# A change to a kernel

A Trainium2 kernel in raw Bass. Each change is traced through the code before it is run; then its result is given, and at the end why.

## The inputs

From the reference program:

~~~python
D_MODEL = 1024
BATCH = 1
SEQ = 2048
DEPTH = 1
DEC_BATCH = 8
DEC_SEQ = 1
PAST_LEN = 16384
PAGE_SIZE = 128
MIX_DIM = D_MODEL
CONV_DIM = MIX_DIM // 2
CONV_W = 3
MLSTM_DIM = MIX_DIM - CONV_DIM
MLSTM_HEADS = 4
MLSTM_DQK = MLSTM_DIM // MLSTM_HEADS
MLSTM_DV = MLSTM_DIM // MLSTM_HEADS
MLSTM_CHUNK = 64
N_MEM = 256
X_HEADS = 4
X_HEAD_DIM = D_MODEL // X_HEADS
D_FF = -(-8 * D_MODEL // (3 * 256)) * 256
IN_DIM = 3 * CONV_DIM + 4 * MLSTM_DIM + 2 * MLSTM_HEADS
EPS = 1e-6
kernel_name = 'hymba_conv_mlstm_memxattn_step'
_drawn_inputs = setup_inputs
def setup_inputs(seed: int = 0) -> dict:
    key = jax.random.key(seed)
    ks = jax.random.split(key, 32)
    nrm = jax.random.normal
    f = jnp.float32
    b_in = 0.02 * nrm(ks[10], (DEPTH, IN_DIM), f)
    b_in = b_in.at[:, -MLSTM_HEADS:].add(jnp.linspace(3.0, 6.0, MLSTM_HEADS, dtype=f))
    return {
        'x_prompt': nrm(ks[0], (BATCH, SEQ, D_MODEL), f),
        'x_sample': nrm(ks[1], (DEC_BATCH, DEC_SEQ, D_MODEL), f),
        'mem_prompt': nrm(ks[2], (BATCH, N_MEM, D_MODEL), f),
        'state_conv': nrm(ks[3], (DEPTH, DEC_BATCH, CONV_W - 1, CONV_DIM), f),
        'state_mlstm_C': 0.3 * nrm(ks[4], (DEPTH, DEC_BATCH, MLSTM_HEADS, MLSTM_DV, MLSTM_DQK), f),
        'state_mlstm_n': 0.3 * nrm(ks[5], (DEPTH, DEC_BATCH, MLSTM_HEADS, MLSTM_DQK), f),
        'state_mlstm_m': nrm(ks[6], (DEPTH, DEC_BATCH, MLSTM_HEADS), f),
        'cache_mem_k': nrm(ks[7], (DEPTH, DEC_BATCH, N_MEM, X_HEADS, X_HEAD_DIM), f),
        'cache_mem_v': nrm(ks[8], (DEPTH, DEC_BATCH, N_MEM, X_HEADS, X_HEAD_DIM), f),
        'g_mix': 1.0 + 0.02 * nrm(ks[9], (DEPTH, D_MODEL), f),
        'w_in': nrm(ks[11], (DEPTH, D_MODEL, IN_DIM), f) * D_MODEL ** -0.5,
        'b_in': b_in,
        'conv_w': nrm(ks[12], (DEPTH, CONV_W, CONV_DIM), f) * CONV_W ** -0.5,
        'g_mh': 1.0 + 0.02 * nrm(ks[13], (DEPTH, MLSTM_DIM), f),
        'w_out': nrm(ks[14], (DEPTH, MIX_DIM, D_MODEL), f) * MIX_DIM ** -0.5,
        'g_cross': 1.0 + 0.02 * nrm(ks[15], (DEPTH, D_MODEL), f),
        'g_mem': 1.0 + 0.02 * nrm(ks[16], (DEPTH, D_MODEL), f),
        'w_xq': nrm(ks[17], (DEPTH, D_MODEL, X_HEADS * X_HEAD_DIM), f) * D_MODEL ** -0.5,
        'w_xkv': nrm(ks[18], (DEPTH, D_MODEL, 2 * X_HEADS * X_HEAD_DIM), f) * D_MODEL ** -0.5,
        'w_xo': nrm(ks[19], (DEPTH, X_HEADS * X_HEAD_DIM, D_MODEL), f) * (X_HEADS * X_HEAD_DIM) ** -0.5,
        'g_ffn': 1.0 + 0.02 * nrm(ks[20], (DEPTH, D_MODEL), f),
        'w_gu': nrm(ks[21], (DEPTH, D_MODEL, 2 * D_FF), f) * D_MODEL ** -0.5,
        'w_down': nrm(ks[22], (DEPTH, D_FF, D_MODEL), f) * D_FF ** -0.5,
        'g_final': 1.0 + 0.02 * nrm(ks[23], (D_MODEL,), f),
    }
def setup_inputs(seed=0):
    import zlib
    import numpy as np
    out = dict(_drawn_inputs(seed))
    spreads = {}
    factors = {'g_mh': 8.0, 'g_cross': 8.0, 'g_mem': 2.854, 'g_ffn': 4.813, 'g_final': 2.893}
    for name, (base, spread) in spreads.items():
        noise = np.random.default_rng([zlib.crc32(name.encode()), seed]).standard_normal(out[name].shape)
        drawn = base * np.exp(spread * noise) if base else spread * noise
        out[name] = __import__('jax').numpy.asarray(drawn.astype(out[name].dtype))
    for name, factor in factors.items():
        out[name] = (out[name] * factor).astype(out[name].dtype)
    return out
~~~

## The kernel

This version passes the check below. Parts that the changes do not touch are left out, as marked.

~~~python
from contextlib import ExitStack
import numpy as np
import concourse.bass as bass
from concourse import mybir
F32 = mybir.dt.float32
F32R = mybir.dt.float32r
ALU = mybir.AluOpType
ACT = mybir.ActivationFunctionType
AX = mybir.AxisListType
P = 128
D = 1024
KT = D // P
NDEC = 8
HEADS = 4
HD = HEADS * NDEC
NMEM = 256
MT = NMEM // P
FF = 2816
NF = FF // P
EPS = 1e-6
ROWS = 32
KSCALE = P ** -0.5
XSCALE = 256 ** -0.5
MASKED = -1e30
BLK = [4, 3, 3, 3, 3]
NB = len(BLK)
DM, DO, DX = 1, 2, 4
WM = 512
CHM = 4
DC = BLK[DM] * P
G_MEM = 16
G_KV = 32
NPRE = 32
NMADE = 5
O_GATE = 0
O_SIG = 1
O_HEAD = O_SIG + HEADS
PER_HEAD = 6
O_OUT = O_HEAD + HEADS * PER_HEAD
O_XQ = O_OUT + KT
O_XO = O_XQ + KT
G_BLK = O_XO + KT
G_ALL = G_KV + NB * G_BLK
G_LOW = G_KV + G_BLK
NS = 6
NP = 3
NR = 6
NT = sum(BLK) * P + NDEC
FT0 = [0, 688, 1372]
FW = [688, 684, 684]
FH = [w // 2 for w in FW]
NFB = len(FW)
NH = max(FH)
FFG = [4, 4, 4, 2, 4, 4]
NG = len(FFG)
PRODUCTS = 7
NU = 8
NQ = 4
LOOK = 5
T_B11, T_B21, T_T4, T_B22, T_T1, T_T2, T_T3 = range(7)
OPERAND = [T_B11, T_B21, T_T2, T_T1, T_T3, T_B22, T_T4]
MADE_AT = {T_T1: 1, T_T2: 2, T_T3: 3, T_T4: 4}
LOAD_AT = {T_B11: 0, T_B21: 1, T_B22: 2, T_T4: 3}
UNITS = []
for _b in range(NFB):
    for _gr, _size in enumerate(FFG):
        UNITS += [(_b, _gr, _f, _p) for _f in range(_size) for _p in range(PRODUCTS)]
# ... lines 68 to 74 stand in the diff
    _done += 2 if _f < 0 else 1
    FINISHED.append(_done)
    _pl += pooled(_u)
    _v += not pooled(_u)
    LOW_V.append(_v)
    LOW_P.append(_pl)
    PAIR.append(_pair)
    ENTRY.append(_entry)
    if _f < 0:
        _entry += 1
    elif _p == PRODUCTS - 1:
        _pair += 1
        _entry += 2
ENTRIES = _entry
UNIT_OF = {}
for _u, (_b, _gr, _f, _p) in enumerate(UNITS):
    if _f < 0:
        UNIT_OF[ENTRY[_u]] = (_u, _u)
    elif _p == PRODUCTS - 1:
        UNIT_OF[ENTRY[_u]] = (_u - 6, _u - 1)
        UNIT_OF[ENTRY[_u] + 1] = (_u, _u - 2)
def unit_at(b, gr, f, p):
    n = (PRODUCTS * NF + KT * NG) * b + PRODUCTS * sum(FFG[:gr]) + KT * gr
    return n + (PRODUCTS * f + p if f >= 0 else PRODUCTS * FFG[gr] + p)
V_KEYS, V_CONV, V_SQUARES, V_MIXED, V_QUERIES, V_MAXIMA, V_PROBS = range(1, 8)
A_ROWS, A_NORM, A_HIGH, A_QUERIES, A_EXP = range(1, 6)
PE_ROWS, PE_DEN, PE_SQUARES, PE_SCORES, PE_OUT = range(1, 6)
POOL_NUM, POOL_SCORES, POOL_VALUES = range(1, 4)
C_BIN = 0
C_BK = 32
C_GI = 36
C_CW = 38
C_GMH = 50
C_GMIX, C_GCROSS, C_GMEM, C_GFFN, C_GFIN = 54, 62, 70, 78, 86
C_EPS = 94
NCST = 96
class Steps:
    def __init__(self, eng, sem):
        self.eng, self.sem, self.n = eng, sem, 0
    def __call__(self, ins):
        ins.then_inc(self.sem, 1)
        self.n += 1
    def settle(self):
        self.eng.wait_ge(self.sem, self.n)
def tok(b):
    return BLK[b] * P
def w_mix(b):
    return tok(b) + (NDEC if b == DM else 0)
def w_out(b):
    return tok(b) + (NDEC if b == DO else 0)
def w_x(b):
    return tok(b) + (NDEC if b == DX else 0)
def tok0(b):
    return sum(BLK[:b]) * P
def ch0(b, h=0):
    return HEADS * sum(BLK[:b]) + h * BLK[b]
def gw(b, off):
    return G_KV + b * G_BLK + off
def slot(g):
    return (g + 3) % NS
def r_mix_at(b):
    return 1 + 3 * b if b else 2
def r_col_at(b):
    return 3 + 3 * b
def r_row_at(b):
    return 5 + 3 * b if b < NB - 1 else 4 + 3 * b
def by_scalar(g):
    if g < G_MEM:
        return False
    off = (g - G_KV) % G_BLK
    return O_GATE < off < O_HEAD or (O_HEAD <= off < O_OUT and (off - O_HEAD) % PER_HEAD < 4)
NROW = 4
def attends(g):
    return g >= G_KV and O_XQ <= (g - G_KV) % G_BLK
def raw(g):
    return g < G_LOW
def leaves(g):
    return g < G_MEM or g >= G_KV and not O_XQ <= (g - G_KV) % G_BLK < O_XO
OUT_COUNT, RAW, STORES, LOADS = [], [], [], []
_n, _raw, _stores, _loads = [0, 0], 0, [0] * NS, [0] * NS
# ... lines 155 to 163 left out
def trunk(nc, x_blk, mem_x, w_kv, w_st, w_dec, cst_d, mats_d, st_conv, st_c, st_n, st_m, kd_d, vd_d,
          w_gu, w_dn, y, o_pconv, o_pc, o_pm, o_mk, o_mv, o_sconv, o_sc, o_sn, o_sm, rows_d, drow_d, vrow_d, qrow_d, prow_d, split_d, made_d, x_d, xn_d):
    with ExitStack() as ctx:
# ... lines 167 to 207 left out
            units = fsb("units", [P, NU, 2, 512], F32R)
# ... lines 209 to 214 left out
        def cut(which, n, at=None):
# ... lines 216 to 301 left out
        unit_hi_done, unit_lo_v, unit_lo_p, s_made, product_done = sems("unit_hi_done unit_lo_v unit_lo_p s_made product_done")
# ... lines 303 to 345 left out
        def unit_width(u):
            _, gr, f, _ = UNITS[u]
            return FFG[gr] * P if f < 0 else 512
        def unit_source(u):
            _, gr, f, p = UNITS[u]
# ... lines 351 to 353 left out
            if p == 3:
                return s1w[:, PAIR[u] % 2, :]
# ... lines 356 to 367 left out
        def _(sp):
# ... lines 369 to 471 left out
            def ffn_weights(q):
                if q >= NQ:
                    a, c = UNIT_OF[q - NQ]
                    sp.wait_ge(unit_lo_p, LOW_P[a])
# ... lines 476 to 478 left out
                b, gr, f, p = UNITS[u]
# ... lines 480 to 553 left out
        def _(pool):
# ... lines 555 to 667 left out
            for u in range(len(UNITS)):
                if pooled(u):
                    w = unit_width(u)
                    pool.wait_ge(unit_hi_done, u + 1)
                    pool.tensor_tensor(units[:, u % NU, 1, 0:w], unit_source(u), units[:, u % NU, 0, 0:w].bitcast(F32),
                                       ALU.subtract).then_inc(unit_lo_p, 1)
        @block.tensor
        def _(pe):
# ... lines 676 to 984 left out
            def unit_ready(u):
                pe.wait_ge(unit_hi_done, u + 1)
                if pooled(u):
                    pe.wait_ge(unit_lo_p, LOW_P[u])
# ... lines 989 to 1073 left out
        def _(act):
# ... lines 1075 to 1112 left out
            def unit_high(u):
                if u >= len(UNITS):
                    return
                _, _, f, p = UNITS[u]
# ... lines 1117 to 1121 left out
                else:
                    act.wait_ge(s_made, 4 * PAIR[u] + {3: 1, 4: 2, 2: 3, 5: 4}[p])
# ... lines 1124 to 1442 left out
            for u, (b, gr, f, p) in enumerate(UNITS):
# ... lines 1444 to 1456 left out
        def _(v):
# ... lines 1458 to 1499 left out
            v.wait_ge(r_done, 1)
            v.memset(acc_mix[:], 0.0).then_inc(mix_acc, 1)
            for g in range(G_MEM):
                dst = mem_k if g < KT else vfeat
                v.wait_ge(group_done, g + 1)
                v.tensor_tensor(dst[:, g % KT, :], kv_bank(g)[:, 0:NMEM], r_res[:, 0:NMEM], ALU.mult).then_inc(out_v, 1)
                if 7 <= g < 11:
                    next_sq(0, 2 * (g - 7))
                if g + NS < G_MEM:
                    w_low(g + NS)
                if 7 <= g < 11:
                    next_sq(0, 2 * (g - 7) + 1)
                if g >= KT:
                    v.wait_ge(mem_hi, g - KT + 1)
                    v.tensor_tensor(act_lo[:, g - KT, NMEM:2 * NMEM], mem_k[:, g - KT, :], act_hi[:, g - KT, NMEM:2 * NMEM].bitcast(F32),
                                    ALU.subtract).then_inc(mem_lo, 1)
            for i in range(NPRE):
                if i % 2:
                    pre_made(v, i)
                    after(v, pre_stored[i % NMADE], 16 * (i // NMADE))
                    v.tensor_copy(made[:, i % NMADE, :], gb[:, (G_MEM + i) % NP, :]).then_inc(pre_v, 1)
                if i < KT:
                    v.wait_ge(mem_hi, KT + i + 1)
                    v.tensor_tensor(act_lo[:, i, 0:NMEM], vfeat[:, i, :], act_hi[:, i, 0:NMEM].bitcast(F32),
                                    ALU.subtract).then_inc(mem_lo, 1)
                elif i < 2 * KT:
                    next_scale(0, i - KT)
                elif i < 3 * KT:
                    next_low(0, i - 2 * KT)
            def evac(g, f):
                v.wait_ge(group_done, g + 1)
                f(gb[:, g % NP, :]).then_inc(out_v, 1)
            def dec_den():
                v.wait_ge(dec_pe, PE_DEN)
                st(v.tensor_scalar(dden, tb[:, HD:2 * HD], -1.0, None, ALU.mult))
                st.settle()
                st(v.tensor_tensor(dden, dden, tb[:, HD:2 * HD], ALU.max))
                st.settle()
                st(v.tensor_tensor(dden.rearrange("p (h t) -> p h t", h=HEADS), dden.rearrange("p (h t) -> p h t", h=HEADS),
                                   dbc[:, :, 2 * NDEC:3 * NDEC], ALU.max))
                st.settle()
                st(v.reciprocal(dden, dden))
            def dec_square():
                v.wait_ge(dec_pool, POOL_NUM)
                st.settle()
                st(v.tensor_tensor(dnum, dnum, dden, ALU.mult))
                st.settle()
                v.tensor_tensor(dsq, dnum, dnum, ALU.mult).then_inc(dec_v, 1)
            def dec_conv():
                u = dcout[:, 1].rearrange("p h t -> p (h t)")
                st(v.tensor_tensor(u, dk_c, dk_h, ALU.mult))
                st(v.tensor_copy(dcout[:, 0], dcin[:, 1]))
                st.settle()
                for tap, src in enumerate((dcin[:, 0], dcin[:, 1], dcout[:, 1])):
                    for h in range(HEADS):
                        hs = slice(h * NDEC, (h + 1) * NDEC)
                        if tap == 0:
                            st(v.tensor_scalar(dy[:, hs], src[:, h, :], col(C_CW + 3 * h), None, ALU.mult))
                        else:
                            st(v.scalar_tensor_tensor(out=dy[:, hs], in0=src[:, h, :], scalar=col(C_CW + 3 * h + tap),
                                                      in1=dy[:, hs], op0=ALU.mult, op1=ALU.add))
                    st.settle()
                v.tensor_tensor(dy[:, 0:HD], dy[:, 0:HD], dk_b, ALU.mult).then_inc(dec_v, 1)
            def dec_out():
                v.wait_ge(dec_a, A_NORM)
                st(v.tensor_tensor(dnum, dnum, dsq, ALU.mult))
                st.settle()
                for h in range(HEADS):
                    hs = slice(h * NDEC, (h + 1) * NDEC)
                    a = v.scalar_tensor_tensor(out=dy[:, HD + h * NDEC:HD + (h + 1) * NDEC], in0=dnum[:, hs], scalar=col(C_GMH + h),
                                               in1=dk_o[:, hs], op0=ALU.mult, op1=ALU.mult)
                a.then_inc(dec_v, 1)
            def dec_low():
                v.wait_ge(dec_a, A_HIGH)
                v.tensor_tensor(act_lo[:, :, DC:DC + NDEC], dy.rearrange("p (k t) -> p k t", k=KT),
                                act_hi[:, :, DC:DC + NDEC].bitcast(F32), ALU.subtract).then_inc(dy_lo, 1)
            def weight_sum(j, i):
                u = [n for n in range(len(UNITS)) if PAIR[n] == j and UNITS[n][2] >= 0][0]
                q = ENTRY[u]
                gate, up, s1 = raw_tile(q), raw_tile(q + 1), s1w[:, j % 2, :]
# ... lines 1580 to 1585 stand in the diff
                elif i == 2:
                    v.wait_ge(unit_lo_p, LOW_P[u])
                    v.wait_ge(s_made, 4 * j + 1)
                    a = v.tensor_tensor(gate[:, 0:512], s1, gate[:, 0:512], ALU.subtract)
                else:
                    v.wait_ge(s_made, 4 * j + 3)
                    a = v.tensor_tensor(gate[:, 512:1024], gate[:, 512:1024], gate[:, 0:512], ALU.subtract)
                a.then_inc(s_made, 1)
            def unit_low(u):
                w = unit_width(u)
                v.wait_ge(unit_hi_done, u + 1)
                v.tensor_tensor(units[:, u % NU, 1, 0:w], unit_source(u), units[:, u % NU, 0, 0:w].bitcast(F32),
                                ALU.subtract).then_inc(unit_lo_v, 1)
            def made_operand(b, i):
                n = FH[b]
                if i == 0:
                    v.wait_ge(t_loaded[LOAD_AT[T_B11]], 16 * b + 16)
                    v.wait_ge(t_loaded[LOAD_AT[T_T4]], 16 * b + 16)
                elif i == 1:
                    v.wait_ge(t_loaded[LOAD_AT[T_B22]], 16 * b + 16)
                    v.wait_ge(t_made, 4 * b + 1)
                elif i == 3:
                    v.wait_ge(t_loaded[LOAD_AT[T_B21]], 16 * b + 16)
                    v.wait_ge(t_made, 4 * b + 3)
                t, a, c = ((T_T1, T_T4, T_B11), (T_T2, T_B22, T_T1), (T_T3, T_B22, T_T4), (T_T4, T_B21, T_T2))[i]
                v.tensor_tensor(tf[:, t, 1, :, 0:n], tf[:, a, 1, :, 0:n], tf[:, c, 1, :, 0:n], ALU.subtract).then_inc(t_made, 1)
            def operand_low(b, i):
                n = FH[b]
                t = OPERAND[i]
                v.wait_ge(t_hi, 7 * b + i + 1)
                v.tensor_tensor(tq[:, t, 1, :, 0:n], tf[:, t, 1, :, 0:n], tq[:, t, 0, :, 0:n].bitcast(F32), ALU.subtract).then_inc(t_lo, 1)
            def hidden_low(b, j, f):
                n = FH[b]
                v.wait_ge(ah_hi, j + 1)
                v.tensor_tensor(ah[:, 1, f, :, 0:n], hf[:, :, 0:n], ah[:, 0, f, :, 0:n].bitcast(F32), ALU.subtract).then_inc(ah_lo, 1)
            def scale_x(b):
                wd = w_x(b)
                v.wait_ge(r_done, r_row_at(b))
                v.wait_ge(x_stored, 32 * b + 32 + 16 * (b == DX))
                for k in range(KT):
                    v.scalar_tensor_tensor(out=x[:, k, 0:wd], in0=x[:, k, 0:wd], scalar=col(C_GFFN + k),
                                           in1=r_res[:, 0:wd], op0=ALU.mult, op1=ALU.mult).then_inc(xn_ready, 1)
            def sum_parts(used):
                v.wait_ge(dw_used, used)
                for part in range(4):
                    for half, bank in enumerate((ta[:, 1, :], td)):
                        dst = dwt[0:NDEC, 0, half * 512:half * 512 + 512]
                        src = bank[32 * part:32 * part + NDEC, :]
                        if part == 0:
                            st(v.tensor_copy(dst, src))
                        elif part < 3:
                            st(v.tensor_tensor(dst, src, dst, ALU.add))
                        else:
                            v.tensor_tensor(dst, src, dst, ALU.add).then_inc(dsum4_done, 1)
                    if part < 3:
                        st.settle()
            v.wait_ge(mats_loaded, 16)
            v.wait_ge(dec_loaded, 48)
            for b, CH in enumerate(BLK):
                TOK = tok(b)
                v.wait_ge(r_done, r_mix_at(b))
                v.memset(acc_mix[:], 0.0).then_inc(mix_acc, 1)
                v.wait_ge(mix_lo, b * 8 + 16)
                st(v.memset(d0[:, 0:TOK], 0.0))
                W = w_mix(b)
                g = gw(b, O_GATE)
                v.wait_ge(gates_out, b + 1)
                v.tensor_tensor(fg[:, 0:W], gb[96:96 + ROWS, g % NP, 0:W], gates[32:32 + ROWS, 0:W], ALU.add).then_inc(f_ready, 1)
                v.tensor_tensor(gi[:, 0:W], gb[64:64 + ROWS, g % NP, 0:W], gi[:, 0:W], ALU.add).then_inc(out_v, 1)
                v.wait_ge(ls_done, b + 1)
                read_out(v, g)
                st(v.scalar_tensor_tensor(out=gt1[:, 0:W], in0=fg[:, 0:W], scalar=0.0, in1=gt1[:, 0:W], op0=ALU.min,
                                          op1=ALU.subtract))
                st.settle()
                st(v.tensor_tensor_scan(brow[:, 0:TOK], reset[:, 0:TOK], gt1[:, 0:TOK], 0.0, ALU.mult, ALU.add))
                st.settle()
                st(v.tensor_tensor(a_row[:, 0:TOK], gi[:, 0:TOK], brow[:, 0:TOK], ALU.subtract))
                st(v.tensor_copy(d0[:, P:TOK:P], brow[:, P - 1:TOK - P:P]))
                st.settle()
                st(v.tensor_tensor_scan(row_m[:, 0:TOK], d0[:, 0:TOK], a_row[:, 0:TOK], m_st[:, 0:1], ALU.add, ALU.max))
# ... lines 1666 to 1857 left out
                v.wait_ge(rcol_done, b + 1)
                st.settle()
                for e in range(5, KT if b < NB - 1 else 0):
                    next_sq(b + 1, e)
                def score_bank(p, t):
                    if p == 0:
                        return gb[:, (gw(b, O_XQ) + t) % NP, :] if t < NP else gm[:, :]
                    return (ta[:, 0, :], ta[:, 1, :], td[:, :], tb[:, :])[t]
                def maxima(p, t):
                    if t < CH - 1:
                        v.wait_ge(s_done, ch0(b) // 2 - 2 * b + p * (CH - 1) + t + 1)
                    else:
                        v.wait_ge(group_done, gw(b, O_XQ) + 4 * p + 4)
                    st(v.tensor_reduce(mx[:, t, :, 0], score_bank(p, t).rearrange("p (h m) -> p h m", h=2), AX.X, ALU.max))
                    st.settle()
                    v.tensor_scalar(mx[:, t, :, 1], mx[:, t, :, 0], r_neg[:, t:t + 1], None, ALU.mult).then_inc(mx_done, 1)
                def normalise(p, t):
                    v.wait_ge(exp_done, ch0(b, 2 * p) + 2 * t + 2)
                    st(v.reciprocal(mx[:, t, :, 3], mx[:, t, :, 2]))
                    st.settle()
                    for i in range(2):
                        v.tensor_scalar(prob[:, t, i, :], prob[:, t, i, :], mx[:, t, i, 3:4], None, ALU.mult).then_inc(p_done, 1)
                def prob_low(h):
                    for mt in range(MT):
                        v.wait_ge(o_hi, b * 8 + 2 * h + mt + 1)
                        bank = gm if b == 0 and h < 2 else (gm, tb)[mt]
                        v.tensor_tensor(act_lo[:, 2 * h + mt, 0:TOK], bank[:, 0:TOK],
                                        act_hi[:, 2 * h + mt, 0:TOK].bitcast(F32), ALU.subtract).then_inc(o_lo, 1)
                for p in range(2):
                    maxima(p, 0)
                    for t in range(1, CH):
                        maxima(p, t)
                        normalise(p, t - 1)
                    normalise(p, CH - 1)
                    prob_low(2 * p)
                    prob_low(2 * p + 1)
                if b == DM:
                    v.wait_ge(dbc_loaded, 64)
                    read_out(v, gw(b, O_HEAD + 3 * PER_HEAD + 2))
                    st(v.tensor_tensor(dki.rearrange("p (h t) -> p h t", h=HEADS), dk_k.rearrange("p (h t) -> p h t", h=HEADS),
                                       dbc[:, :, NDEC:2 * NDEC], ALU.mult))
                    st(v.tensor_tensor(dn.rearrange("p (h t) -> p h t", h=HEADS), dn.rearrange("p (h t) -> p h t", h=HEADS),
                                       dbc[:, :, 0:NDEC], ALU.mult))
                    st.settle()
                    st(v.tensor_tensor(dn, dn, dki, ALU.add))
                    st.settle()
                    v.tensor_tensor(dden, dn, dk_q, ALU.mult).then_inc(dec_v, 1)
                W = w_x(b)
                for e in range(4 if b < NB - 1 else 0):
                    next_scale(b + 1, e)
                for e in range(3 if b < NB - 1 else 0):
                    next_low(b + 1, e)
                clear_res(1, W)
                for e in range(KT):
                    res_tile(gw(b, O_XO + e), e, 1, None, W)
                    if b < NB - 1:
                        if e + 4 < KT:
                            next_scale(b + 1, e + 4)
                        if e + 3 < KT:
                            next_low(b + 1, e + 3)
                    if b == DO + 1 and e == 6:
                        v.wait_ge(dec_pe, PE_SCORES)
                        st(v.tensor_reduce(dmx[0:HD, 0:1], tb[0:HD, 0:NMEM], AX.X, ALU.max))
                        st.settle()
                        v.tensor_scalar(dmx[0:HD, 1:2], dmx[0:HD, 0:1], -XSCALE, None, ALU.mult).then_inc(dec_v, 1)
                    if b == NB - 1:
                        if e == 3:
                            v.wait_ge(pt_done, NB * 8)
                            made_operand(0, 0)
                            weight_sum(0, 0)
                            weight_sum(0, 1)
                        if e == 4:
                            made_operand(0, 1)
                            unit_low(1)
                            weight_sum(0, 2)
                        if e == 5:
                            made_operand(0, 2)
                            made_operand(0, 3)
                            weight_sum(0, 3)
                            unit_low(2)
# ... lines 1938 to 1944 stand in the diff
                if b == DO + 1:
                    v.wait_ge(dec_a, A_EXP)
                    st(v.reciprocal(dmx[0:HD, 3:4], dmx[0:HD, 2:3]))
                    st.settle()
                    v.tensor_scalar(pd, pd, dmx[0:HD, 3:4], None, ALU.mult).then_inc(dec_v, 1)
                if b == DM:
                    dec_den()
            def evacuate(b, gr, m):
                n = FH[b]
                v.wait_ge(product_done, FINISHED[unit_at(b, gr, -1, m)])
                if gr == 0 and m == 0:
                    v.wait_ge(xf_loaded, 64 * b + 64)
                for half in range(2):
                    v.tensor_tensor(xf[:, m, half, 0:n], xf[:, m, half, 0:n], down_bank(gr, m, half)[:, 0:n], ALU.add).then_inc(evac_done, 1)
            def square_sum(b, m):
                n = FH[b]
                v.wait_ge(fin_sq, 8 * b + m + 1)
                v.wait_ge(fin_acc, 6 * b + m - 1)
                v.tensor_tensor(accf[:, :, 0:n], accf[:, :, 0:n], sqf[:, :, 0:n], ALU.add).then_inc(fin_acc, 1)
            def final_scale(b, m):
                n = FH[b]
                v.wait_ge(r_done, r_fin_at(b))
                v.scalar_tensor_tensor(out=xf[:, m, :, 0:n], in0=xf[:, m, :, 0:n], scalar=col(C_GFIN + m), in1=rf[:, :, 0:n],
                                       op0=ALU.mult, op1=ALU.mult).then_inc(y_ready, 1)
            def scale_tile(k):
                wd = w_x(NB - 1)
                v.wait_ge(r_done, r_row_at(NB - 1))
                v.wait_ge(x_stored, 32 * NB + 16)
                v.scalar_tensor_tensor(out=x[:, k, 0:wd], in0=x[:, k, 0:wd], scalar=col(C_GFFN + k),
                                       in1=r_res[:, 0:wd], op0=ALU.mult, op1=ALU.mult).then_inc(xn_ready, 1)
            def pair_step(u, b, gr, f, p):
                n = FH[b]
                j = pair_of(b, gr, f)
                gate, low, high = bank_set(gr + f)
                if p == 0 and f:
                    hidden_low(b, j - 1, f - 1)
                if p == 1:
                    v.wait_ge(product_done, FINISHED[u])
                    v.wait_ge(copied, 3 * j + 1)
                    v.tensor_tensor(gf[:, 0, 0:n], low[:, 0:n], sp_1[:, 0:n], ALU.add).then_inc(g_done, 1)
                if p == 4:
                    v.wait_ge(product_done, FINISHED[u])
                    v.wait_ge(copied, 3 * j + 3)
                    v.tensor_tensor(c22[:, 0:n], gate[:, 0:n], sp_5[:, 0:n], ALU.add).then_inc(c22_done, 1)
                if p == 5:
                    v.wait_ge(product_done, FINISHED[u])
                    v.tensor_tensor(gf[:, 1, 0:n], high[:, 0:n], sp_q[:, 0:n], ALU.add).then_inc(g_done, 1)
                if p == 6:
                    v.wait_ge(product_done, FINISHED[u])
                    v.wait_ge(silu_done, 2 * j + 2)
                    v.wait_ge(c22_done, j + 1)
                    v.tensor_tensor(hf[:, 0, 0:n], gate[:, 0:n], ef[:, 0, 0:n], ALU.mult)
                    v.tensor_tensor(hf[:, 1, 0:n], ef[:, 1, 0:n], c22[:, 0:n], ALU.mult).then_inc(h_done, 1)
                if gr == 0 and f in (1, 2) and p % 2 == 0:
                    m = (f - 1) * 4 + p // 2
                    if b:
                        final_scale(b - 1, m)
                    else:
                        scale_tile(m)
            for u, (b, gr, f, p) in enumerate(UNITS):
                if f >= 0:
                    pair_step(u, b, gr, f, p)
                else:
                    if p == 0:
                        hidden_low(b, pair_of(b, gr, FFG[gr] - 1), FFG[gr] - 1)
                    evacuate(b, gr, p)
                    if gr == NG - 1:
                        if 2 <= p:
                            square_sum(b, p - 1)
                        if b < NFB - 1:
                            for i in {4: (0, 1), 5: (2, 3)}.get(p, ()):
                                made_operand(b + 1, i)
                            for i in {6: (0, 1), 7: (2, 3)}.get(p, ()):
                                operand_low(b + 1, i)
                if gr == 0 and f == 0 and p < 3:
                    operand_low(b, p + 4)
                for ahead, i in ((6, 0), (5, 1), (4, 2), (2, 3)):
                    if u + ahead < len(UNITS) and UNITS[u + ahead][2] >= 0 and UNITS[u + ahead][3] == 0:
                        weight_sum(PAIR[u + ahead], i)
                if u + LOOK - 1 < len(UNITS) and not pooled(u + LOOK - 1):
                    unit_low(u + LOOK - 1)
# ... lines 2026 to 2132 left out
~~~

## The check

Each version is built for the chip and then run in the instruction-level simulator with its race detector on. The run must end, and the outputs must be finite and agree with the reference within bounds. A version can fail by a data race, a semaphore race, a deadlock, NaN or inf, wrong values, a read of memory that it has not written, or a refusal by the build. The simulator fills memory that was never written with NaN and refuses most reads of bytes that still belong to an earlier tile.

## Change 1, to the kernel above

~~~diff
--- before.py
+++ after.py
@@ -68,7 +68,7 @@
         UNITS += [(_b, _gr, -1, _m) for _m in range(KT)]
 def pooled(u):
     _, _, f, p = UNITS[u]
-    return f < 0 or p in (0, 6)
+    return f < 0 or p in (0, 3, 6)
 FINISHED, LOW_V, LOW_P, PAIR, ENTRY = [], [], [], [], []
 _done, _v, _pl, _pair, _entry = 0, 0, 0, 0, 0
 for _u, (_b, _gr, _f, _p) in enumerate(UNITS):
@@ -1580,6 +1580,8 @@
                 if i == 0:
                     raw_ready(v, q)
                     raw_ready(v, q + 1)
+                    if j > 1:
+                        v.wait_ge(unit_lo_p, LOW_P[[n for n in range(len(UNITS)) if PAIR[n] == j - 2 and UNITS[n][3] == 3 and UNITS[n][2] >= 0][0]])
                     a = v.tensor_tensor(s1, up[:, 0:512], up[:, 512:1024], ALU.add)
                 elif i == 1:
                     a = v.tensor_tensor(up[:, 0:512], gate[:, 0:512], up[:, 0:512], ALU.subtract)
@@ -1938,7 +1940,8 @@
                         if e == 6:
                             operand_low(0, 0)
                             operand_low(0, 1)
-                            unit_low(3)
+                            if not pooled(3):
+                                unit_low(3)
                         if e == 7:
                             operand_low(0, 2)
                             operand_low(0, 3)
~~~

### Trace

1. Hunks in order.
- `pooled`: units with `p == 3` move from the Vector engine to the Pool engine. This touches `LOW_V`, `LOW_P`, `FINISHED`'s neighbouring tables, `unit_lo_v`, `unit_lo_p`, `unit_ready`, and both low loops.
- `weight_sum`, `i == 0`: for `j > 1`, a wait on `unit_lo_p` before `s1w[:, j % 2, :]` is written.
- Prologue, `e == 6`: `unit_low(3)` is skipped when unit 3 is pooled.

2. Counts. The tables use `_pl += pooled(_u)` and `_v += not pooled(_u)`, so they follow the new predicate. First trips: `LOW_P` is 1 at unit 0, 2 at unit 3, 3 at unit 6, 4 at unit 7, 5 at unit 10. `LOW_V` is 1, 2, 2, 3, 4, 4 over units 1 to 6. Pool walks `for u in range(len(UNITS))` with `if pooled(u)` and increments once each, so it reaches exactly `LOW_P[u]` after unit u.

3. Is any p = 3 unit made low twice or never? On Vector, the main loop calls `unit_low(u + LOOK - 1)`, first index 4, only if not pooled. The prologue makes 1 and 2, and formerly 3. Unit 3 is now skipped there and Pool does it. A missed guard would have over-counted `unit_lo_v`; the third hunk closes that.

4. Who writes what Pool now reads? `unit_source` for p = 3 is `s1w[:, PAIR[u] % 2, :]`, written by `v.tensor_tensor(s1, ...)` with `a.then_inc(s_made, 1)`. Scalar waits `s_made >= 4 * PAIR[u] + 1` for p = 3 before its high part, then Pool waits `unit_hi_done >= u + 1`. The chain is Vector, Scalar, Pool through completion increments, so the sum has landed. The other operand is that high part itself.

5. Does the next write of `s1w` overtake Pool's read? Pair 2 begins at unit 14. At u = 8, `weight_sum(2, 0)` waits `LOW_P[3]` = 2, which is Pool's completion of pair 0's p = 3 read. The comprehension filters `UNITS[n][2] >= 0`, so down units sharing a `PAIR` value are excluded. Pairs 0 and 1 write fresh halves. Scalar's read precedes Pool's through `unit_hi_done`. Vector's own read of `s1` in `i == 2` is complete before `i == 3` passes `s_made >= 4 * j + 3`. Covered by the added wait, and already by the older `unit_lo_p` wait of pair j - 1's `i == 2`.

6. Can that wait deadlock? For pair 2, at u = 8, it needs unit 3, and for the last pair 65 (start 591, called at u = 585) it needs unit 580, count 327. In a middle trip, the first pair of a group is summed from a down unit, with p = 3 of two pairs back far behind. The needed unit depends on `s_made` from `weight_sum(j - 2, 0)`, already issued. No cycle appears.

7. The older wait, `i == 2`: `unit_lo_p >= LOW_P[u]` for p = 0 of pair j. Pool must now first do p = 3 of j - 1. At u = 3 for pair 1, it needs units 0, 3, 6, 7, count 4. Unit 3 needs only `s_made >= 1`, from the prologue; units 6 and 7 were needed before as well. No new blocked producer.

8. Raw tile release. `UNIT_OF` gives the gate tile (p0, p5) and the up tile (p6, p4). These remain Pool and Vector respectively; p = 3 reads `s1w`, not a raw tile. The load waits `LOW_P[a]`; the remaining lines are left out, but the roles of a and c did not change.

9. Consumer and slot reuse. `unit_ready` waits `LOW_P[u]` for pooled units. Slot `u % NU` is rewritten eight units later; Pool's write sits behind `unit_hi_done`, as it does for units 0 and 6. Scalar's reuse guard is in a left-out part, so it is not quoted.

10. Prologue memory. Unit 3's low half may now be written earlier than `e == 6`. Scalar's unit 3 follows `s_made >= 1`, which follows `v.wait_ge(pt_done, NB * 8)`. Whether `units` overlays a buffer still read at e = 4 or 5 depends on left-out allocation; nothing printed shows such a reader.

11. Legality. Pool forbids PSUM. `units` is `fsb(..., F32R)`, and Pool already writes its other low halves in the same form with the F32 bitcast. `s1w`'s declaration is left out, so its memory is not confirmed by a printed line. The Trainium skill's GPSIMD page says Q7 cores are not mutually ordered across consecutive instructions; here core partitions match between operands and no Pool result is read by the next one.

12. Forecast: a pass. The riskiest access is Pool's late read of `s1w` against pair j's rewrite, covered by the `unit_lo_p` waits, the older one and the added one. The residual doubt is the unseen placement of `s1w` and `units`.

Verdict before the run: it passes the check (chance of passing: 86 in 100).

### Result

The version passed the check. It also gave the right result on a Trainium2 chip.

## Why change 1 passed

A near version failed with a data race:

~~~text
RaceCondition: Single-core race (core 0)
WRITE(units) without proper synchronization with prior op WRITE(units) which is Pool instruction #508, but this WRITE is only synchronized with Pool instructions through #507.
Prior Instruction I-2545 :  PL TensorTensor wait:S[unit_hi_done]>=4 out=[dt.float32r@units_set+3584:[[8192, 128], [1, 512]]] in=[dt.float32@s1w_set:[[1024, 128], [1, 512]], dt.float32@units_set+3072:[[8192, 128], [1, 512]]] op=AluOpType.subtract  update:S[unit_lo_p]++1
[cut]
~~~

From that version to this one:

~~~diff
--- before.py
+++ after.py
@@ -1941,5 +1941,6 @@
                             operand_low(0, 0)
                             operand_low(0, 1)
-                            unit_low(3)
+                            if not pooled(3):
+                                unit_low(3)
                         if e == 7:
                             operand_low(0, 2)
~~~

The riskiest point is the hand-placed call in the prologue at `e == 6`. Moving `p == 3` into `pooled` changes the Pool loop, `unit_ready` and the main Vector loop, all of which test `pooled`. The prologue called `unit_low(3)` without that test. The line `if not pooled(3):` now skips it, so unit 3's low half has one writer.

The near version differs only in that guard. Its message names Pool's write to `units_set+3584`, which is slot 3, low half (3 * 1024 + 512), waiting `unit_hi_done` >= 4 and reading `s1w_set`. The second write is not named; it is likely Vector's `unit_low(3)`. That call waits for the same `unit_hi_done` value and for no `unit_lo_p` that covers unit 3, so nothing orders the two writes. In the kernel before the change the same call was sound, because Pool skipped unit 3.

The other new risk is Pool reading `s1w` while a later sum overwrites it. `v.wait_ge(unit_lo_p, LOW_P[...])` for pair `j - 2` covers it, but the older wait on `unit_lo_p` in `weight_sum(j - 1, 2)`, issued earlier, already does; a version without the added wait was not run. The rule, from the code and the message: each unit's low half needs exactly one writing engine and one counted write.

The trace in hindsight. The forecast was right. Step 3 decided it: unit 3 is skipped in the Vector prologue and done by Pool. It named only the over-count of `unit_lo_v`; the near run stopped first on the unordered double write to `units`, a consequence it did not state. Steps 4 and 5 rightly close the `s1w` read and rewrite. Recounted: `LOW_P[3]` = 2, `LOW_P[7]` = 4, last pair 65 starting at 591, unit 580 at count 327. Step 7's clause that unit 3 needs only `s_made >= 1` is false: Pool waits for `unit_hi_done` >= 4, and that count includes unit 2 (p = 2), whose high part waits for `s_made` >= 3. The prologue supplies that too, through `weight_sum(0, 2)` at `e == 4`, so the step's conclusion stands. Steps 8, 9, 10 and 11 left load waits, slot reuse, overlay and the memory of `s1w` to left-out lines. The build and check settle these for the checker, and the chip gave the right result.

To carry over. When a predicate moves work from one engine to another, find every hand-placed call that bypasses the predicate, such as a prologue, and check that each result still has one writer. Check also that the source buffer's next write waits for the new reader.
